# Final gate and final-norm tail re-split into uneven token segments, with new output layout and slot assignment

A Trainium2 kernel in Tile, reviewed for correctness before it was run.

## The reference

~~~python
import jax, jax.numpy as jnp
from jax import lax
import numpy as np
D_MODEL = 2048
BATCH = 1
SEQ = 512
DEPTH = 1
DEC_BATCH = 8
DEC_SEQ = 8
PAST_LEN = 4096
PAGE_SIZE = 128
HEAD_DIM = 128
C_A = D_MODEL // 2
C_B = D_MODEL - C_A
H_A = C_A // HEAD_DIM
H_B = C_B // HEAD_DIM
CONV_A = 31
CHUNK = 128
FFN_CONV = 3
D_FF = ((8 * D_MODEL // 3 + 255) // 256) * 256
D_PLE = 256
EPS = 1e-6
kernel_name = "hybrid_conformer_gmlp_decoder_step"
def rmsnorm(x, g):
    x32 = x.astype(jnp.float32)
    y = x32 * lax.rsqrt(jnp.mean(x32 * x32, axis=-1, keepdims=True) + EPS)
    return (y * g.astype(jnp.float32)).astype(x.dtype)
def head_layernorm(x, n_heads, g, b):
    shp = x.shape
    xh = x.astype(jnp.float32).reshape(shp[:-1] + (n_heads, shp[-1] // n_heads))
    mu = jnp.mean(xh, axis=-1, keepdims=True)
    xc = xh - mu
    var = jnp.mean(xc * xc, axis=-1, keepdims=True)
    y = (xc * lax.rsqrt(var + EPS)).reshape(shp)
    return (y * g.astype(jnp.float32) + b.astype(jnp.float32)).astype(x.dtype)
def causal_dwconv(x_ext, w, bias):
    c = x_ext.shape[-1]
    out = lax.conv_general_dilated(
        x_ext, w[:, None, :].astype(x_ext.dtype), window_strides=(1,), padding='VALID',
        dimension_numbers=('NWC', 'WIO', 'NWC'), feature_group_count=c)
    return out + bias.astype(out.dtype)
def chunk_spatial_gate(u, v, w_s, b_s):
    bsz, t, c = v.shape
    lc = min(t, CHUNK)
    n = -(-t // lc)
    pad = n * lc - t
    vp = jnp.pad(v, ((0, 0), (0, pad), (0, 0))).reshape(bsz, n, lc, H_B, HEAD_DIM)
    mask = jnp.tril(jnp.ones((lc, lc), dtype=bool))
    w = jnp.where(mask, w_s[:, :lc, :lc], 0).astype(v.dtype)
    mixed = jnp.einsum('hts,bnshd->bnthd', w, vp)
    mixed = mixed + b_s[:, :lc].T.astype(v.dtype)[None, None, :, :, None]
    mixed = mixed.reshape(bsz, n * lc, c)[:, :t]
    return u * mixed
def layer(x, p, conv_hist, ffn_hist, g_mix, w_in, w_dw_a, b_dw_a, g_ln_a, b_ln_a,
          g_ln_v, b_ln_v, w_s, b_s, w_out, g_ffn, w_up, w_dw_f, b_dw_f, w_down,
          g_ple, w_ple_gate, w_ple_proj):
    t = x.shape[1]
    h = rmsnorm(x, g_mix)
    z = h @ w_in
    a_val = z[..., :C_A]
    a_gate = z[..., C_A:2 * C_A]
    u = z[..., 2 * C_A:2 * C_A + C_B]
    v = z[..., 2 * C_A + C_B:]
    a = a_val * jax.nn.sigmoid(a_gate)
    a_ext = jnp.concatenate([conv_hist.astype(a.dtype), a], axis=1)
    a_out = jax.nn.silu(head_layernorm(causal_dwconv(a_ext, w_dw_a, b_dw_a), H_A, g_ln_a, b_ln_a))
    new_conv_hist = a_ext[:, -(CONV_A - 1):]
    u = jax.nn.gelu(u)
    v_n = head_layernorm(jax.nn.gelu(v), H_B, g_ln_v, b_ln_v)
    b_out = chunk_spatial_gate(u, v_n, w_s, b_s)
    last_start = ((t - 1) // CHUNK) * CHUNK
    chunk_v = v_n[:, last_start:]
    x = x + jnp.concatenate([a_out, b_out], axis=-1) @ w_out
    up = rmsnorm(x, g_ffn) @ w_up
    up_ext = jnp.concatenate([ffn_hist.astype(up.dtype), up], axis=1)
    upc = causal_dwconv(up_ext, w_dw_f, b_dw_f)
    x = x + (jax.nn.silu(upc[..., :D_FF]) * upc[..., D_FF:]) @ w_down
    new_ffn_hist = up_ext[:, -(FFN_CONV - 1):]
    gate = jax.nn.sigmoid(rmsnorm(x, g_ple) @ w_ple_gate)
    x = x + gate * (p @ w_ple_proj)
    return x, new_conv_hist, new_ffn_hist, chunk_v
def setup_inputs(seed: int = 0) -> dict:
    key = jax.random.key(seed)
    ks = jax.random.split(key, 32)
    f32 = jnp.float32
    nrm = lambda k, shp, s: jax.random.normal(k, shp, f32) * s
    return {
        "x_prompt": nrm(ks[0], (BATCH, SEQ, D_MODEL), 1.0),
        "x_sample": nrm(ks[1], (DEC_BATCH, DEC_SEQ, D_MODEL), 1.0),
        "p_prompt": nrm(ks[2], (DEPTH, BATCH, SEQ, D_PLE), 1.0),
        "p_sample": nrm(ks[3], (DEPTH, DEC_BATCH, DEC_SEQ, D_PLE), 1.0),
        "state_conv_a": nrm(ks[4], (DEPTH, DEC_BATCH, CONV_A - 1, C_A), 0.5),
        "state_ffn_conv": nrm(ks[5], (DEPTH, DEC_BATCH, FFN_CONV - 1, 2 * D_FF), 1.0),
        "g_mix": 1.0 + nrm(ks[6], (DEPTH, D_MODEL), 0.1),
        "w_in": nrm(ks[7], (DEPTH, D_MODEL, 2 * C_A + 2 * C_B), D_MODEL ** -0.5),
        "w_dw_a": nrm(ks[8], (DEPTH, CONV_A, C_A), CONV_A ** -0.5),
        "b_dw_a": nrm(ks[9], (DEPTH, C_A), 0.02),
        "g_ln_a": 1.0 + nrm(ks[10], (DEPTH, C_A), 0.1),
        "b_ln_a": nrm(ks[11], (DEPTH, C_A), 0.02),
        "g_ln_v": 1.0 + nrm(ks[12], (DEPTH, C_B), 0.1),
        "b_ln_v": nrm(ks[13], (DEPTH, C_B), 0.02),
        "w_s": nrm(ks[14], (DEPTH, H_B, CHUNK, CHUNK), CHUNK ** -0.5),
        "b_s": nrm(ks[15], (DEPTH, H_B, CHUNK), 0.02),
        "w_out": nrm(ks[16], (DEPTH, C_A + C_B, D_MODEL), (C_A + C_B) ** -0.5),
        "g_ffn": 1.0 + nrm(ks[17], (DEPTH, D_MODEL), 0.1),
        "w_up": nrm(ks[18], (DEPTH, D_MODEL, 2 * D_FF), D_MODEL ** -0.5),
        "w_dw_f": nrm(ks[19], (DEPTH, FFN_CONV, 2 * D_FF), FFN_CONV ** -0.5),
        "b_dw_f": nrm(ks[20], (DEPTH, 2 * D_FF), 0.02),
        "w_down": nrm(ks[21], (DEPTH, D_FF, D_MODEL), D_FF ** -0.5),
        "g_ple": 1.0 + nrm(ks[22], (DEPTH, D_MODEL), 0.1),
        "w_ple_gate": nrm(ks[23], (DEPTH, D_MODEL, D_MODEL), D_MODEL ** -0.5),
        "w_ple_proj": nrm(ks[24], (DEPTH, D_PLE, D_MODEL), D_PLE ** -0.5),
        "g_final": 1.0 + nrm(ks[25], (D_MODEL,), 0.1),
    }
def reference(x_prompt, x_sample, p_prompt, p_sample, state_conv_a, state_ffn_conv,
              g_mix, w_in, w_dw_a, b_dw_a, g_ln_a, b_ln_a, g_ln_v, b_ln_v, w_s, b_s,
              w_out, g_ffn, w_up, w_dw_f, b_dw_f, w_down, g_ple, w_ple_gate, w_ple_proj,
              g_final):
    xp, xs = x_prompt, x_sample
    conv_p, conv_s, ffn_p, ffn_s, cv_p, cv_s = [], [], [], [], [], []
    for i in range(DEPTH):
        params = (g_mix[i], w_in[i], w_dw_a[i], b_dw_a[i], g_ln_a[i], b_ln_a[i],
                  g_ln_v[i], b_ln_v[i], w_s[i], b_s[i], w_out[i], g_ffn[i], w_up[i],
                  w_dw_f[i], b_dw_f[i], w_down[i], g_ple[i], w_ple_gate[i], w_ple_proj[i])
        hist_a0 = jnp.zeros((xp.shape[0], CONV_A - 1, C_A), xp.dtype)
        hist_f0 = jnp.zeros((xp.shape[0], FFN_CONV - 1, 2 * D_FF), xp.dtype)
        xp, ca, cf, cv = layer(xp, p_prompt[i], hist_a0, hist_f0, *params)
        conv_p.append(ca); ffn_p.append(cf); cv_p.append(cv)
        xs, ca, cf, cv = layer(xs, p_sample[i], state_conv_a[i], state_ffn_conv[i], *params)
        conv_s.append(ca); ffn_s.append(cf); cv_s.append(cv)
    y_prompt = rmsnorm(xp, g_final)
    y_sample = rmsnorm(xs, g_final)
    return (y_prompt, y_sample, jnp.stack(conv_p), jnp.stack(conv_s), jnp.stack(ffn_p),
            jnp.stack(ffn_s), jnp.stack(cv_p), jnp.stack(cv_s))
_drawn_inputs = setup_inputs
def setup_inputs(seed=0):
    import zlib
    import numpy as np
    out = dict(_drawn_inputs(seed))
    spreads = {}
    factors = {'b_dw_a': 3.487,
     'b_ln_a': 6.928,
     'b_ln_v': 2.774,
     'b_s': 5.907,
     'b_dw_f': 4.402,
     'g_ple': 3.654}
    for name, (base, spread) in spreads.items():
        noise = np.random.default_rng([zlib.crc32(name.encode()), seed]).standard_normal(out[name].shape)
        drawn = base * np.exp(spread * noise) if base else spread * noise
        out[name] = __import__('jax').numpy.asarray(drawn.astype(out[name].dtype))
    for name, factor in factors.items():
        out[name] = (out[name] * factor).astype(out[name].dtype)
    return out
~~~

## The kernel before

This version passed the check below.

Parts that the change does not touch are left out, as marked.

~~~python
from collections import deque
from contextlib import ExitStack
import concourse.bass as bass
import concourse.tile as tile
from concourse import mybir
from concourse._compat import with_exitstack
F32 = mybir.dt.float32
F32R = mybir.dt.float32r
AF = mybir.ActivationFunctionType
ALU = mybir.AluOpType
PSUM = bass.MemoryType.PSUM
P = 128
D = 2048
KT = D // P
SEQ = 512
DB, DS = 8, 8
HT = 288
TOK = 2 * HT
NA = 8
NB = 8
TAPS = 31
HIST = TAPS - 1
DFF = 5632
NF = DFF // P
DPLE = 256
EPS = 1e-6
EXT = DB * (2 + DS) + 2 + SEQ
RATE1, RATE2, RATE3 = 1.65, 1.7, 1.0
LAST = [14, 15]
LATE = [5, 6, 7]
LATER = [0, 1, NF - 1]
ORDER = [j for j in range(NF) if j not in LATER] + LATER
DOWN = [(False, ORDER[:6]), (True, ORDER[6:14]), (True, ORDER[14:22]), (True, ORDER[22:30]),
        (True, ORDER[30:38]), (False, ORDER[38:])]
RATE_D = [1.6, 0.33, 0.33, 0.33, 0.33, 0.0]
RATE_E = 0.6
PAUSE = [1.5, 4.0, 2.0, 2.0, 2.0, 2.0]
HGRP = 6
PRODS = [1, 6, 5, 7, 2, 4, 3]
VEC = {}
_n = 0
for _name, _w in (("g_mix", KT), ("w_dw_a", NA * TAPS), ("b_dw_a", NA), ("g_ln_a", NA), ("b_ln_a", NA),
                  ("g_ffn", KT), ("w_dw_f", 2 * NF * 3), ("b_dw_f", 2 * NF), ("g_ple", KT), ("g_final", KT)):
    VEC[_name] = _n
    _n += _w
NVEC = _n
UNIT = 8
SUB = 4
def plan():
    groups = []
    def add(phase, w, outs, ks):
        groups.append((phase, [(w, m) for m in outs], list(ks)))
    ks = range(KT)
    def gate(i):
        return NA + i
    def val(i):
        return i
    def vee(j):
        return 3 * NA + j
    def you(j):
        return 2 * NA + j
    add("mix", "w_in", [gate(0), val(0), gate(1)], ks)
    add("mix", "w_in", [val(1)], ks)
    for i in range(2, NA):
        add("mix", "w_in", [vee(i - 2)], ks)
        add("mix", "w_in", [you(i - 2)], ks)
        add("mix", "w_in", [gate(i)], ks)
        add("mix", "w_in", [val(i)], ks)
    add("mix", "w_in", [vee(NB - 2)], ks)
    add("mix", "w_in", [you(NB - 2)], ks)
    add("mix", "w_in", [vee(NB - 1), you(NB - 1)], ks)
    early = [k for k in range(KT) if k not in LATE]
    add("out", "w_out", [0, 1, 2], early)
    for m in range(3, KT):
        add("out", "w_out", [m], early)
    add("out2", "w_out", [0, 1, 2], LATE)
    for m in range(3, KT):
# ... lines 78 to 80 left out
    for j in range(NF):
        add("up", "w_up", [j, NF + j], ks)
    for c, (summed, js) in enumerate(DOWN):
        if summed:
            for m in range(0, KT, 4):
# ... lines 86 to 88 left out
        for m in range(3, KT):
            add(f"down{c}", "w_down", [m], js)
    add("ple", "w_ple_gate", [0, 1, 2], ks)
    for m in range(3, KT):
        if m not in LAST:
            add("ple", "w_ple_gate", [m], ks)
    for m in LAST:
        add("tail", "w_ple_gate", [m], ks)
    return groups
def weight_order():
    tiles, pieces = [], []
    for phase, outs, ks in plan():
        n = len(tiles)
        if phase == "up":
            (w, a), (_, b) = outs
# ... lines 104 to 106 left out
        elif phase.startswith("quad"):
            w, m = outs[0]
            for row, odd in ((0, 0), (1, 0), (1, 1), (0, 1)):
                tiles += [(w, k, m + 2 * pair + row) for pair in range(2) for k in ks[odd::2]]
            pieces += [(n // UNIT, prod, half) for prod in PRODS for half in range(2)]
        else:
            tiles += [(w, k, m) for k in ks for w, m in outs]
            for s in range(-(-n // SUB), -(-len(tiles) // SUB)):
                pieces.append((s * SUB // UNIT, s % 2))
    assert len(tiles) % UNIT == 0
    return tiles, pieces
@with_exitstack
def trunk_kernel(ctx: ExitStack, tc: tile.TileContext, A, O):
    nc = tc.nc
    groups = plan()
    order, pieces = weight_order()
    n_w = len(order)
    pool = ctx.enter_context(tc.tile_pool(name="sb", bufs=1))
    psum = ctx.enter_context(tc.tile_pool(name="ps", bufs=1, space=PSUM))
    dram = ctx.enter_context(tc.tile_pool(name="dram", bufs=1, space=bass.MemoryType.DRAM))
    def tl(shape, tag, name, bufs=1, dt=F32):
        return pool.tile(shape, dt, tag=tag, name=name, bufs=bufs)
    def tmp(name, shape=(P, 2, HT)):
        return tl(list(shape), "t", name, bufs=6)
    raws, parts = {}, {}
    early = [k for k in range(KT) if k not in LATE]
    TAGS = ([f"{n}{k}" for k in early for n in ("xh", "xl")] + [f"hd{n}" for n in range(12)]
            + [f"res{k}" for k in range(KT - 2)] + [f"{n}{k}" for k in LATE[:2] for n in ("xh", "xl")])
    SPARE = [f"xh{LATE[2]}", f"xl{LATE[2]}", f"res{KT - 2}", f"res{KT - 1}"]
    by_kind = {n: [TAGS[7 * q + n] for q in range(KT // 2)] for n in range(7)}
    HOMES = deque(x for n in (2, 3, 4, 0, 1, 5, 6) for x in by_kind[n])
    STAGE = [HOMES.pop() for _ in range(6)]
    LAST_W, LAST_Y = [], []
    def load_unit(u):
        if u in raws or u * UNIT >= n_w:
            return
        t = tl([P, UNIT * P], "raw", f"raw{u}", bufs=5)
        if u == 0:
            nc.sync.dma_start(t[:, : SUB * P], A["wstream"][u][:, : SUB * P])
            nc.sync.dma_start(t[:, SUB * P :], A["wstream"][u][:, SUB * P :])
        else:
            nc.sync.dma_start(t, A["wstream"][u])
        raws[u] = t
    sums = {}
    NEEDS = {1: 2, 6: 2, 5: 2, 7: 2, 2: 3, 4: 3, 3: 3}
    def quarter(u, n, half):
        return raws[u + n][:, half * SUB * P : (half + 1) * SUB * P]
    def add_up(s):
        if s in added or s >= len(pieces) or len(pieces[s]) == 2:
            return
        added.add(s)
# ... lines 158 to 160 left out
        x, y = (SPARE[half], f"sx{u}_{half}"), (SPARE[2 + half], f"sy{u}_{half}")
        add = lambda out, a, b: nc.vector.tensor_tensor(out=out, in0=a, in1=b, op=ALU.add)
        if prod == 6:
            sums["x", half] = tl([P, SUB * P], *x)
# ... lines 165 to 177 left out
    def prepare(s):
        if s in parts or s >= len(pieces):
            return
        for a in range(s, s + 3):
            add_up(a)
        p = pieces[s]
        if len(p) == 2:
            for a in range(4):
                load_unit(p[0] + a)
# ... lines 187 to 189 left out
        else:
            src = quarter(p[0], {1: 0, 2: 3, 4: 2}[p[1]], p[2])
        spare = s - (len(pieces) - 4)
        if spare < 0:
            h = tl([P, SUB * P], "wh", f"wh{s}", bufs=4, dt=F32R)
            l = tl([P, SUB * P], "wl", f"wl{s}", bufs=4, dt=F32R)
        else:
            h = tl([P, SUB * P], LAST_W[2 * spare], f"wh{s}", dt=F32R)
            l = tl([P, SUB * P], LAST_W[2 * spare + 1], f"wl{s}", dt=F32R)
        nc.scalar.activation(h, src, AF.Copy)
        nc.vector.tensor_tensor(out=l, in0=src, in1=h.bitcast(F32), op=ALU.subtract)
        parts[s] = (h, l)
    at = {"tile": 0}
    def weights(i=None):
        n = at["tile"] if i is None else at["tile"] + i
        s = n // SUB
        for a in range(s, s + (4 if s >= 3 else 2)):
            prepare(a)
        if i is None:
            at["tile"] += 1
        h, l = parts[s]
# ... lines 211 to 215 left out
    def v(name, i):
# ... lines 217 to 219 left out
        return vec[:, c : c + 1]
    xh, xl = {}, {}
    def split_in(k, src, scale, tags=None):
        tags = tags or (f"xh{k}", f"xl{k}")
        h = tl([P, 2, HT], tags[0], f"xh{k}", dt=F32R)
        l = tl([P, 2, HT], tags[1], f"xl{k}", dt=F32R)
        if scale is None:
            nc.scalar.activation(h, src, AF.Copy)
            nc.vector.tensor_tensor(out=l, in0=src, in1=h.bitcast(F32), op=ALU.subtract)
        else:
            nc.scalar.activation(h, src, AF.Copy, scale=scale)
            nc.vector.scalar_tensor_tensor(out=l, in0=src, scalar=scale, in1=h.bitcast(F32),
                                           op0=ALU.mult, op1=ALU.subtract)
        xh[k], xl[k] = h, l
    ss = {}
    def add_square(src, first):
        if first:
            ss["t"] = tl([P, 2, HT], "ssq", "ssq")
            tc.keep_in_program_order(nc.scalar.activation(ss["t"], src, AF.Square))
        else:
            q = tmp("sq")
            tc.keep_in_program_order(nc.scalar.activation(q, src, AF.Square))
            nc.vector.tensor_tensor(out=ss["t"], in0=ss["t"], in1=q, op=ALU.add)
    def misc(shape, name):
        return psum.tile(shape, F32, tag="misc", name=name, bufs=2)
    def rms():
        r = tl([P, 2, HT], "r", "r")
        for h in range(2):
            ps = misc([P, HT], "rps")
            nc.tensor.matmul(ps, ones_d, ss["t"][:, h, :], start=True, stop=True)
            nc.scalar.activation(r[:, h, :], ps, AF.Sqrt, bias=eps_t)
            nc.vector.reciprocal(r[:, h, :], r[:, h, :])
        return r
    warm = tl([P, 1], "early", "warm", bufs=2)
    nc.vector.memset(warm, 1.0)
    nc.scalar.activation(warm, warm, AF.Square)
    x0 = []
    for k in range(KT):
        x0.append(tl([P, 2, HT], f"res{k}", f"x0_{k}"))
        nc.sync.dma_start(x0[k], A["xT"][k])
        if k in (0, 1, 2, 9, 13):
            load_unit({9: 3, 13: 4}.get(k, k))
    nc.sync.dma_start(vec, A["vecs"][:, KT:])
    ones_d = tl([P, P], "ones_d", "ones_d")
    nc.gpsimd.memset(ones_d, 1.0 / D)
    eps_t = tl([P, 1], "eps", "eps_t")
    nc.gpsimd.memset(eps_t, EPS)
# ... lines 267 to 277 left out
    def load_mixing():
        for q in range(2):
            t = tl([P, 4, P], f"hd{q}", f"wsT{q}")
            nc.sync.dma_start(t, A["wsT"][:, 4 * q : 4 * q + 4, :])
            nc.gpsimd.affine_select(out=t, in_=t, pattern=[[0, 4], [1, P]], compare_op=ALU.is_ge,
                                    fill=0.0, base=0, channel_multiplier=-1)
# ... lines 284 to 286 left out
        for b in range(DB):
            nc.sync.dma_start(wsb[b * DS : (b + 1) * DS, :, b * DS : (b + 1) * DS], A["wsT"][0:DS, :, 0:DS])
        nc.gpsimd.affine_select(out=wsb, in_=wsb, pattern=[[0, NB], [1, DB * DS]], compare_op=ALU.is_ge,
                                fill=0.0, base=0, channel_multiplier=-1)
        wsT.append(wsb)
        for n, (name, tag) in enumerate((("b_s", 3), ("g_ln_v", 5), ("b_ln_v", 7))):
            rows[name] = []
            for q in range(2):
                t = tl([P, 4, P], f"hd{tag + q}", f"{name}{q}")
                nc.sync.dma_start(t, A[name][4 * q : 4 * q + 4, :].rearrange("(o h) c -> o h c", o=1)
                                    .to_broadcast([P, 4, P]))
                rows[name].append(t)
    def row(name, h):
# ... lines 300 to 306 left out
    def deal():
        state["credit"] += state["rate"]
        if chain:
            take(chain)
        while (urgent or todo) and state["credit"] > 0:
            take(urgent or todo)
        if not (urgent or todo):
            state["credit"] = min(state["credit"], 0.0)
    def settle(done):
        while not done():
            take(urgent or chain or todo)
        state["credit"] = max(state["credit"], 0.0)
    def halves(ap):
        return ap.rearrange("p (a b) -> p a b", a=2)
    def seqs(ap):
        return ap.rearrange("p a (b c) -> p a b c", c=DS)
    res, mix = {}, {}
    held = {}
    r = {}
    def gate_done(i, z):
        g = tmp(f"ag{i}")
        nc.vector.tensor_tensor(out=g, in0=z, in1=r["t"], op=ALU.mult)
        nc.scalar.activation(g, g, AF.Sigmoid)
        nc.vector.tensor_tensor(out=g, in0=g, in1=r["t"], op=ALU.mult)
        held["gate", i] = g
    def val_done(i, acc):
        settle(lambda: i < 3 or i - 3 in mix)
        g = held.pop(("gate", i))
        ep = tl([P, HIST + SEQ], f"hd{9 + i % 3}", f"ep{i}")
        es = tl([P, DB, HIST + DS], "es", f"es{i}", bufs=3)
        nc.gpsimd.memset(ep[:, :HIST], 0.0)
        tc.keep_in_program_order(nc.gpsimd.dma_start(es[:, :, :HIST], A["histA"][i]))
        nc.vector.tensor_tensor(out=halves(ep[:, HIST:]), in0=acc[:, :, :256], in1=g[:, :, :256], op=ALU.mult)
        nc.vector.tensor_tensor(out=es[:, :, HIST:].rearrange("p (a b) c -> p a b c", a=2),
                                in0=seqs(acc[:, :, 256:HT]), in1=seqs(g[:, :, 256:HT]), op=ALU.mult)
        nc.gpsimd.dma_start(O["conv_a_prompt"][i], ep[:, SEQ:])
        nc.gpsimd.dma_start(O["conv_a_sample"][i], es[:, :, DS:])
# ... lines 344 to 463 left out
    x1_d = [dram.tile([P, 2, HT], F32, tag=f"x1d{m}", name=f"x1d{m}") for m in range(KT)]
    proj_d = [dram.tile([P, 2, HT], F32, tag=f"pjd{m}", name=f"pjd{m}") for m in range(KT)]
    hid_d = [dram.tile([P, 2, HT], F32, tag=f"hid{j}", name=f"hidd{j}") for j in range(NF)]
    up_d = {m: dram.tile([P, 2, HT], F32, tag=f"upd{m}", name=f"upd{m}") for j in LATER for m in (j, NF + j)}
    sums_x = []
    def sum_in(q):
        def scaled():
            g = []
            for n in range(2):
# ... lines 473 to 518 left out
    def conv_f(j, m, z):
        box = {}
        def scaled():
            hist, last, s = rows_of(j)
            s += m // NF
# ... lines 524 to 577 left out
    def fetch(c):
        summed, js = DOWN[c]
        if summed:
            parts = [fetch_two(c, j) for j in zip(js[::2], js[1::2])]
            n = min(len(parts), len(HOMES) // 7)
        else:
            parts = [fetch_hidden(j) for j in js]
            n = len(parts)
        steps = [parts[0][0], (PAUSE[c], lambda: None)]
        for i in range(len(parts)):
            rest = parts[i][1](grab(c, 7 if summed else 2)) if i < n else []
            steps += rest[:1] + [load for load, _ in parts[i + 1 : i + 2]] + rest[1:]
        return steps, lambda: [f for _, rest in parts[n:] for f in rest(grab(c, 7))]
    def fetch_two(c, j):
        box = []
        def load():
            for m, tag in ((j[0], "cv"), (j[1], "vn")):
                box.append(tl([P, 2, HT], tag, f"hq{m}", bufs=2))
                nc.scalar.dma_start(box[-1], hid_d[m])
        return (0.0, load), lambda tags: sum_steps(lambda: box, tags, f"h{j[0]}", sums_h.setdefault(c, []))
    def fetch_hidden(j):
        box = []
        def load():
            box.append(tmp(f"hq{j}"))
            nc.sync.dma_start(box[0], hid_d[j])
        return (0.0, load), lambda tags: [(0.7, lambda: split_hidden(j, tags, box[0]))]
    sums_h = {}
    def sub(out, x, y):
        nc.vector.tensor_tensor(out=out, in0=x, in1=y, op=ALU.subtract)
    later = {}
    def down_four(c, ms):
        ones, sixes, fives = (psum.tile([P, 2, 512], F32, tag="acc", name=f"acc{c}_{ms[0]}_{n}", bufs=3)
# ... lines 610 to 615 left out
        for prod in PRODS:
            on = prod not in (1, 6, 5)
            if ms[-1] == KT - 1 and prod == 7:
                state["rate"] = RATE_E
                HOMES.extend(homes[c][7 * n + kind] for kind in (2, 3, 4) for n in range(len(sums_h[c])))
                homes[c] = [homes[c][7 * n + kind] for kind in (0, 1, 5, 6) for n in range(len(sums_h[c]))]
                todo.extend(later[c]())
            for pair in range(2):
                dst = place[prod][:, pair, :HT]
                for k, two in enumerate(sums_h[c]):
                    wh, wl = weights()
                    bh, bl = two[prod]
                    end = k == len(sums_h[c]) - 1
                    nc.tensor.matmul(dst, wh, bh, start=k == 0 and not on, stop=False, skip_group_check=on)
                    nc.tensor.matmul(dst, wh, bl, start=False, stop=False, skip_group_check=on)
                    nc.tensor.matmul(dst, wl, bh, start=False, stop=end, skip_group_check=on)
                deal()
            acc = place[prod][:, :, :HT]
# ... lines 634 to 651 left out
    def up_pair(j):
        ones, sixes, fives = (banks[n][:, 0, :HT] for n in range(3))
        place = {1: ones, 2: ones, 6: sixes, 7: sixes, 4: sixes, 5: fives, 3: fives}
        a = tl([P, 2, HT], "cv", f"ua{j}", bufs=2)
        b = tl([P, 2, HT], "vn", f"ub{j}", bufs=2)
        first = tl([P, HT], "q", f"uf{j}", bufs=2)
        u = tl([P, HT], "q", f"uu{j}", bufs=2)
        for prod in PRODS:
            if j == NF - 1 and prod == 7:
                state["rate"] = 0.8
                urgent.extend(fetch(0)[0])
            for k in range(KT // 2):
                wh, wl = weights()
                bh, bl = sums_x[k][prod]
                on = prod not in (1, 6, 5)
                nc.tensor.matmul(place[prod], wh, bh, start=k == 0 and not on, stop=False, skip_group_check=on)
                nc.tensor.matmul(place[prod], wh, bl, start=False, stop=False, skip_group_check=on)
                nc.tensor.matmul(place[prod], wl, bh, start=False, stop=k == KT // 2 - 1, skip_group_check=on)
                if k % SUB == SUB - 1:
                    deal()
# ... lines 672 to 687 left out
        else:
            todo.extend(convolve(j, lambda: (a, b)))
    x1s = {}
    def load_x1(m):
        if m < KT:
            x1s[m] = tmp(f"xs{m}")
            nc.sync.dma_start(x1s[m], x1_d[m])
    prev = None
    ple = {}
    state["rate"] = RATE1
    last_of, first_of = {}, {}
    for gi, (phase, outs, ks) in enumerate(groups):
        last_of[phase] = gi
        first_of.setdefault(phase, gi)
    n_down = f"down{len(DOWN) - 1}"
    x_tags = []
    pj = {}
    def load_proj(m):
        if m not in pj:
            pj[m] = tmp(f"pp{m}") if m in LAST else tl([P, 2, HT], "cv" if m % 2 else "vn", f"pp{m}", bufs=2)
            nc.sync.dma_start(pj[m], proj_d[m])
    for gi, (phase, outs, ks) in enumerate(groups):
        w0 = outs[0][0]
        final = gi == last_of[phase]
        if phase == "out" and prev == "mix":
            settle(lambda: not urgent and all(k in mix for k in ks))
            for k in ks:
                if k not in split_now:
                    split_in(k, mix[k], None)
        if phase == "out2" and prev == "out":
            settle(lambda: not (urgent or chain or todo))
            state["credit"], state["rate"] = 0.0, 1.75
            for k in ks:
                split_in(k, mix[k], None)
            r.clear()
            for k in range(DPLE // P):
                pt = tmp(f"p{k}")
                nc.sync.dma_start(pt, A["pT"][k])
                h = tl([P, 2, HT], "cv", f"ph{k}", bufs=2, dt=F32R)
                l = tl([P, 2, HT], "vn", f"pl{k}", bufs=2, dt=F32R)
                nc.scalar.activation(h, pt, AF.Copy)
                nc.vector.tensor_tensor(out=l, in0=pt, in1=h.bitcast(F32), op=ALU.subtract)
# ... lines 730 to 732 left out
        if phase == "up" and prev != "up":
            settle(lambda: not todo)
            state["credit"], state["rate"] = 0.0, 0.36
            for n in range(3):
                banks[n] = psum.tile([P, 2, 512], F32, tag="acc", name=f"acc_up{n}", bufs=3)
            rows_of(ORDER[0])
        if phase[:4] in ("down", "quad") and phase != prev:
            c = int(phase[4:])
            settle(lambda: not (urgent or c and todo))
            state["credit"], state["rate"] = 0.0, RATE_D[c]
            if c:
# ... lines 744 to 749 left out
            if phase == n_down:
                got = [HOMES.popleft() for _ in range(KT)]
                for m in range(KT):
                    res[m] = tl([P, 2, HT], got[m], f"x1r_{m}")
                    nc.gpsimd.dma_start(res[m], x1_d[m])
                free = [*HOMES, *STAGE, *SPARE]
                x_tags.extend(zip(free[::2], free[1::2]))
                LAST_W.extend(homes[c][:8])
                LAST_Y.extend(homes[c][8:])
        if phase == "ple" and prev != "ple":
            r["t"] = rms()
        if phase == "mix":
            state["rate"] = RATE3 if final else RATE1
        if phase == "out":
            state["rate"] = RATE3 if len(outs) == 3 else RATE2
        prev = phase
        if phase == "tail":
            break
        if phase == "up":
            j = outs[0][1]
            if j == 0:
                todo.append((0.0, lambda: load_x1(0)))
                for m in range(KT):
                    todo.append((0.0, lambda m=m: load_x1(m + 1)))
                    todo.append((0.7, lambda m=m: add_square(x1s.pop(m), m == 0)))
                todo.append((0.0, lambda: r.update(t=rms())))
            up_pair(j)
            continue
# ... lines 778 to 780 left out
        accs = [psum.tile([P, 2, 512], F32, tag="acc", name=f"acc{gi}_{n}", bufs=3) for n in range(len(outs))]
        xr = {}
        if phase == "out":
            for _, m in outs:
                xr[m] = tmp(f"xr{m}")
                nc.sync.dma_start(xr[m], A["xT"][m])
        if phase == "ple":
            for _, m in outs:
                load_proj(m)
        split_now = set()
        if gi == 0:
            prepare(0)
            split_in(0, x0[0], v("g_mix", 0))
            split_in(1, x0[1], v("g_mix", 1))
        for ki, k in enumerate(ks):
            if gi == 0 and k == 10:
                load_mixing()
            if w0 == "w_down":
                settle(lambda k=k: k in hid)
                bh, bl = hid[k]
            elif w0 == "w_ple_proj":
                bh, bl = ple[k]
            else:
                bh, bl = xh[k], xl[k]
            for n, (w, m) in enumerate(outs):
                wh, wl = weights()
                st, sp = ki == 0, ki == len(ks) - 1
                for h in range(2):
                    nc.tensor.matmul(accs[n][:, h, :HT], wh, bh[:, h, :], start=st, stop=False)
                for h in range(2):
                    nc.tensor.matmul(accs[n][:, h, :HT], wh, bl[:, h, :], start=False, stop=False)
                for h in range(2):
                    nc.tensor.matmul(accs[n][:, h, :HT], wl, bh[:, h, :], start=False, stop=sp)
                if at["tile"] % SUB == 0:
                    deal()
            if gi == 0:
                if k + 2 < KT:
                    split_in(k + 2, x0[k + 2], v("g_mix", k + 2))
                if k >= 2:
                    add_square(x0[k - 2], k == 2)
            if final and phase == "mix" and k in mix and k not in LATE:
                split_in(k, mix[k], None)
                split_now.add(k)
        first_gate = None
        if gi == 0:
            add_square(x0[KT - 2], False)
            add_square(x0[KT - 1], False)
            first_gate = tmp("ag_raw")
            nc.scalar.activation(first_gate, accs[0][:, :, :HT], AF.Copy)
            r["t"] = rms()
        for n, (w, m) in enumerate(outs):
            acc = accs[n]
            if w == "w_in":
                if m < NA:
                    val_done(m, acc)
                elif m < 2 * NA:
                    gate_done(m - NA, acc[:, :, :HT] if first_gate is None or n else first_gate)
                elif m < 3 * NA:
                    you_done(m - 2 * NA, acc)
                else:
                    vee_done(m - 3 * NA, acc)
            elif w == "w_out":
                if phase == "out":
                    res[m] = tl([P, 2, HT], f"res{m}", f"x1_{m}")
                    nc.vector.tensor_tensor(out=res[m], in0=acc[:, :, :HT], in1=xr[m], op=ALU.add)
                else:
                    nc.vector.tensor_tensor(out=res[m], in0=acc[:, :, :HT], in1=res[m], op=ALU.add)
                    nc.gpsimd.dma_start(x1_d[m], res[m])
                    if m % 2:
                        todo.extend(sum_in(m // 2))
            elif w == "w_down":
                if phase != n_down:
                    a = tl([P, 2, HT], STAGE[m % 4], f"o{phase}_{m}")
                    nc.scalar.activation(a, acc[:, :, :HT], AF.Copy)
                    nc.gpsimd.dma_start(x1_d[m], a, accum_op=ALU.add)
                else:
                    nc.vector.tensor_tensor(out=res[m], in0=acc[:, :, :HT], in1=res[m], op=ALU.add)
                    split_in(m, res[m], v("g_ple", m), x_tags[m])
                    add_square(res[m], m == 0)
            elif w == "w_ple_proj":
                tag = "pa" if m % 4 == 2 else "r" if m % 4 == 0 else "ssq" if m in (1, 5, 9) else None
                a = tl([P, 2, HT], tag, f"pa{m}") if tag else tmp(f"pa{m}")
                nc.scalar.activation(a, acc[:, :, :HT], AF.Copy)
                nc.gpsimd.dma_start(proj_d[m], a)
            else:
                g = tmp(f"pg{m}")
                nc.vector.tensor_tensor(out=g, in0=acc[:, :, :HT], in1=r["t"], op=ALU.mult)
                nc.scalar.activation(g, g, AF.Sigmoid)
                nc.vector.tensor_tensor(out=g, in0=pj[m], in1=g, op=ALU.mult)
                nc.vector.tensor_tensor(out=res[m], in0=res[m], in1=g, op=ALU.add)
                add_square(res[m], m == 0)
                if m >= 2:
                    load_proj(m + 1)
                if m + 1 in LAST:
                    for a in LAST:
                        load_proj(a)
    accs = {m: psum.tile([P, 2, 512], F32, tag="acc", name=f"acc_{m}", bufs=3) for m in LAST}
    gates = {m: tmp(f"pg{m}") for m in LAST}
    squares = {m: tmp(f"sq{m}") for m in LAST}
    def gate_half(m, h, then=None):
        acc = accs[m]
        for k in range(KT):
            wh, wl = weights(LAST.index(m) * KT + k)
            nc.tensor.matmul(acc[:, h, :HT], wh, xh[k][:, h, :], start=k == 0, stop=False)
            nc.tensor.matmul(acc[:, h, :HT], wh, xl[k][:, h, :], start=False, stop=False)
            nc.tensor.matmul(acc[:, h, :HT], wl, xh[k][:, h, :], start=False, stop=k == KT - 1)
            if k == 9 and then is not None:
                then()
        with tc.high_priority(offset=400):
            gate_rest(m, h, acc)
    def gate_rest(m, h, acc):
        g = gates[m][:, h, :]
        nc.vector.tensor_tensor(out=g, in0=acc[:, h, :HT], in1=r["t"][:, h, :], op=ALU.mult)
        sig[m, h] = nc.scalar.activation(g, g, AF.Sigmoid).ins
        p = pj[m][:, h, :]
        nc.vector.tensor_tensor(out=p, in0=g, in1=p, op=ALU.mult)
        x = res[m][:, h, :]
        nc.vector.tensor_tensor(out=x, in0=x, in1=p, op=ALU.add)
        nc.scalar.activation(squares[m][:, h, :], x, AF.Square)
        if m == LAST[-1]:
            early = tl([P, 1], "early", f"early{h}", bufs=2)
            nc.scalar.activation(early, squares[m][:, h, :1], AF.Sqrt)
    def finish_half(h):
        ps = misc([P, HT], "rps")
        nc.tensor.matmul(ps, ones_d, ss["t"][:, h, :], start=True, stop=False)
        for m in LAST:
            nc.tensor.matmul(ps, ones_d, squares[m][:, h, :], start=False, stop=m == LAST[-1])
        f = tl([P, HT], "q", f"rf{h}", bufs=2)
        with tc.high_priority(offset=400):
            root = nc.scalar.activation(f, ps, AF.Sqrt, bias=eps_t).ins
            nc.vector.reciprocal(f, f)
        with tc.issue_after(root):
            scale_half(1, rest if h == 0 else LAST)
        for q in range(KT // 2):
            if h == 0:
                y = tl([P, 2, HT], "cv" if q % 2 else "vn", f"y{h}_{q}", bufs=2)
                for k in range(2):
                    x = res[2 * q + k][:, h, :]
                    nc.vector.tensor_tensor(out=y[:, k, :], in0=x, in1=f, op=ALU.mult)
            else:
                y = scaled[q]
                nc.vector.tensor_tensor(out=y, in0=y, in1=f.unsqueeze(1).to_broadcast([P, 2, HT]), op=ALU.mult)
            nc.sync.dma_start(O["yT"][2 * q : 2 * q + 2, :, h, :].rearrange("k p t -> p k t"), y)
    scaled, sig = {}, {}
    def scale_half(h, ks):
        for k in ks:
            x = res[k][:, h, :]
            if h == 0:
                o = x
            else:
                if k % 2 == 0:
                    tag, bufs = (LAST_Y[k // 2], 1) if k < 8 else ("raw", 5) if k < 14 else ("cv", 2)
                    scaled[k // 2] = tl([P, 2, HT], tag, f"y1_{k // 2}", bufs=bufs)
                o = scaled[k // 2][:, k % 2, :]
            nc.scalar.activation(o, x, AF.Copy, scale=v("g_final", k))
    rest = range(KT - len(LAST))
    gate_half(LAST[0], 0)
    with tc.issue_after(sig[LAST[0], 0]):
        scale_half(0, rest)
    gate_half(LAST[1], 0)
    scale_half(0, LAST)
    gate_half(LAST[0], 1, lambda: finish_half(0))
    gate_half(LAST[1], 1)
    finish_half(1)
_OUTS = [("yT", (KT, P, 2, HT)), ("conv_a_prompt", (NA, P, HIST)), ("conv_a_sample", (NA, P, DB, HIST)),
         ("ffn_conv", (P, 2 * NF, DB + 1, 2)), ("chunk_v_prompt", (P, NB * P)), ("chunk_v_sample", (DB * DS, NB * P))]
def _tokens(prompt, sample):
    import numpy as np
    c = prompt.shape[-1]
    a = np.concatenate([prompt.reshape(2, 256, c), sample.reshape(2, 32, c)], axis=1)
    return np.ascontiguousarray(a.transpose(2, 0, 1)).reshape(c // P, P, 2, HT)
def kernel(**inputs):
    import numpy as np
    import concourse.bacc as _bacc
    import concourse.tile as _tile
    from concourse.bass_utils import run_bass_kernel_spmd as _run
    I = {k: np.asarray(a) for k, a in inputs.items()}
    W = {k: I[k][0] for k in ("w_in", "w_out", "w_up", "w_down", "w_ple_gate", "w_ple_proj")}
    stream = np.stack([W[w][k * P : (k + 1) * P, m * P : (m + 1) * P] for w, k, m in weight_order()[0]])
    n = stream.shape[0]
    stream = np.ascontiguousarray(stream.reshape(n // UNIT, UNIT, P, P).transpose(0, 2, 1, 3))
    def chan(a):
        a = a.reshape(a.shape[:-1] + (-1, P))
        a = np.moveaxis(a, (-1, -2), (0, 1))
        return a.reshape(P, -1)
    vecs = np.concatenate([chan(I[k][0]) if k != "g_final" else chan(I[k]) for k in VEC], axis=1)
    arrays = {
        "wstream": stream.reshape(n // UNIT, P, UNIT * P),
        "vecs": np.ascontiguousarray(vecs),
        "xT": _tokens(I["x_prompt"][0], I["x_sample"]),
        "pT": _tokens(I["p_prompt"][0, 0], I["p_sample"][0]),
        "wsT": np.ascontiguousarray(I["w_s"][0].transpose(2, 0, 1)),
        "b_s": np.ascontiguousarray(I["b_s"][0]),
        "g_ln_v": np.ascontiguousarray(I["g_ln_v"][0].reshape(NB, P)),
        "b_ln_v": np.ascontiguousarray(I["b_ln_v"][0].reshape(NB, P)),
        "histA": np.ascontiguousarray(I["state_conv_a"][0].transpose(2, 0, 1)).reshape(NA, P, DB, HIST),
    }
    hf = I["state_ffn_conv"][0].transpose(2, 0, 1).reshape(2, NF, P, DB, 2)[:, ORDER]
    arrays["histF"] = np.ascontiguousarray(hf.transpose(2, 1, 0, 3, 4)).reshape(P, 2 * NF, DB, 2)
    nc = _bacc.Bacc("TRN2", target_bir_lowering=False, num_devices=1, dynamic_dma_scratch_size=8192)
    A = {k: nc.dram_tensor(f"in_{k}", a.shape, F32, kind="ExternalInput").ap() for k, a in arrays.items()}
    O = {k: nc.dram_tensor(f"out_{k}", s, F32, kind="ExternalOutput").ap() for k, s in _OUTS}
    with _tile.TileContext(nc) as tc:
        trunk_kernel(tc, A, O)
    g = _run(nc, [{f"in_{k}": a for k, a in arrays.items()}], core_ids=[0]).results[0]
    g = {k: np.asarray(g[f"out_{k}"]) for k, _ in _OUTS}
    y = g["yT"].reshape(D, 2, HT).transpose(1, 2, 0)
    y_prompt = np.ascontiguousarray(y[:, :256]).reshape(1, SEQ, D)
    y_sample = np.ascontiguousarray(y[:, 256:]).reshape(DB, DS, D)
    cap = np.ascontiguousarray(g["conv_a_prompt"].reshape(NA * P, HIST).T)[None, None]
    cas = np.ascontiguousarray(g["conv_a_sample"].reshape(NA * P, DB, HIST).transpose(1, 2, 0))[None]
    f = g["ffn_conv"].reshape(P, NF, 2, DB + 1, 2)[:, np.argsort(ORDER)]
    f = f.transpose(3, 4, 2, 1, 0).reshape(DB + 1, 2, 2 * DFF)
    ffp = np.ascontiguousarray(f[DB:])[None]
    ffs = np.ascontiguousarray(f[:DB])[None]
    cvp = np.ascontiguousarray(g["chunk_v_prompt"])[None, None]
    cvs = np.ascontiguousarray(g["chunk_v_sample"]).reshape(1, DB, DS, NB * P)
    return y_prompt, y_sample, cap, cas, ffp, ffs, cvp, cvs
~~~

## The change

The tail, which finishes the last two gate columns and the final RMS norm, used to process two equal halves of 288 tokens. It now processes a first segment of 320 tokens and a second of 256, so that less work remains after the last matmul. Each segment gets its own output tensor laid out partition-first. Staging buffers move to slots that fit the new sizes, the last square moves to VectorE, the Sqrt table is warmed earlier, and the final stores are shared between the sync and scalar queues.

~~~diff
--- before.py
+++ after.py
@@ -26,8 +26,9 @@
 EPS = 1e-6
 EXT = DB * (2 + DS) + 2 + SEQ
 RATE1, RATE2, RATE3 = 1.65, 1.7, 1.0
 LAST = [14, 15]
+SEGS = [(0, 320), (320, TOK)]
 LATE = [5, 6, 7]
 LATER = [0, 1, NF - 1]
 ORDER = [j for j in range(NF) if j not in LATER] + LATER
 DOWN = [(False, ORDER[:6]), (True, ORDER[6:14]), (True, ORDER[14:22]), (True, ORDER[22:30]),
@@ -874,76 +875,83 @@
                 if m + 1 in LAST:
                     for a in LAST:
                         load_proj(a)
     accs = {m: psum.tile([P, 2, 512], F32, tag="acc", name=f"acc_{m}", bufs=3) for m in LAST}
-    gates = {m: tmp(f"pg{m}") for m in LAST}
-    squares = {m: tmp(f"sq{m}") for m in LAST}
-    def gate_half(m, h, then=None):
-        acc = accs[m]
+    gates = {m: tmp(f"pg{m}", (P, TOK)) for m in LAST}
+    squares = {m: tmp(f"sq{m}", (P, TOK)) for m in LAST}
+    scaled, sig = {}, {}
+    def of(t, n):
+        return t.rearrange("p a b -> p (a b)")[:, SEGS[n][0] : SEGS[n][1]]
+    def gate_seg(m, n, then=None):
+        acc = accs[m][:, n, : SEGS[n][1] - SEGS[n][0]]
         for k in range(KT):
             wh, wl = weights(LAST.index(m) * KT + k)
-            nc.tensor.matmul(acc[:, h, :HT], wh, xh[k][:, h, :], start=k == 0, stop=False)
-            nc.tensor.matmul(acc[:, h, :HT], wh, xl[k][:, h, :], start=False, stop=False)
-            nc.tensor.matmul(acc[:, h, :HT], wl, xh[k][:, h, :], start=False, stop=k == KT - 1)
-            if k == 9 and then is not None:
+            bh, bl = of(xh[k], n), of(xl[k], n)
+            nc.tensor.matmul(acc, wh, bh, start=k == 0, stop=False)
+            nc.tensor.matmul(acc, wh, bl, start=False, stop=False)
+            nc.tensor.matmul(acc, wl, bh, start=False, stop=k == KT - 1)
+            if k == 8 and then is not None:
                 then()
         with tc.high_priority(offset=400):
-            gate_rest(m, h, acc)
-    def gate_rest(m, h, acc):
-        g = gates[m][:, h, :]
-        nc.vector.tensor_tensor(out=g, in0=acc[:, h, :HT], in1=r["t"][:, h, :], op=ALU.mult)
-        sig[m, h] = nc.scalar.activation(g, g, AF.Sigmoid).ins
-        p = pj[m][:, h, :]
+            gate_rest(m, n, acc)
+    def gate_rest(m, n, acc):
+        a, b = SEGS[n]
+        g, q = gates[m][:, a:b], squares[m][:, a:b]
+        last = n and m == LAST[-1]
+        nc.vector.tensor_tensor(out=g, in0=acc, in1=of(r["t"], n), op=ALU.mult)
+        sig[m, n] = nc.scalar.activation(g, g, AF.Sigmoid).ins
+        if last:
+            warm = tl([P, 1], "early", "early", bufs=2)
+            nc.scalar.activation(warm, g[:, :1], AF.Sqrt)
+        p, x = of(pj[m], n), of(res[m], n)
         nc.vector.tensor_tensor(out=p, in0=g, in1=p, op=ALU.mult)
-        x = res[m][:, h, :]
         nc.vector.tensor_tensor(out=x, in0=x, in1=p, op=ALU.add)
-        nc.scalar.activation(squares[m][:, h, :], x, AF.Square)
-        if m == LAST[-1]:
-            early = tl([P, 1], "early", f"early{h}", bufs=2)
-            nc.scalar.activation(early, squares[m][:, h, :1], AF.Sqrt)
-    def finish_half(h):
-        ps = misc([P, HT], "rps")
-        nc.tensor.matmul(ps, ones_d, ss["t"][:, h, :], start=True, stop=False)
+        if last:
+            nc.vector.tensor_tensor(out=q, in0=x, in1=x, op=ALU.mult)
+        else:
+            nc.scalar.activation(q, x, AF.Square)
+    def finish_seg(n):
+        a, b = SEGS[n]
+        ps = misc([P, b - a], "rps")
+        nc.tensor.matmul(ps, ones_d, of(ss["t"], n), start=True, stop=False)
         for m in LAST:
-            nc.tensor.matmul(ps, ones_d, squares[m][:, h, :], start=False, stop=m == LAST[-1])
-        f = tl([P, HT], "q", f"rf{h}", bufs=2)
+            nc.tensor.matmul(ps, ones_d, squares[m][:, a:b], start=False, stop=m == LAST[-1])
+        f = factors[n]
         with tc.high_priority(offset=400):
             root = nc.scalar.activation(f, ps, AF.Sqrt, bias=eps_t).ins
             nc.vector.reciprocal(f, f)
         with tc.issue_after(root):
-            scale_half(1, rest if h == 0 else LAST)
+            scale_seg(1, LAST if n else rest)
         for q in range(KT // 2):
-            if h == 0:
-                y = tl([P, 2, HT], "cv" if q % 2 else "vn", f"y{h}_{q}", bufs=2)
+            if n == 0:
+                y = tl([P, 2, b - a], "raw", f"y{n}_{q}", bufs=5)
                 for k in range(2):
-                    x = res[2 * q + k][:, h, :]
-                    nc.vector.tensor_tensor(out=y[:, k, :], in0=x, in1=f, op=ALU.mult)
+                    nc.vector.tensor_tensor(out=y[:, k, :], in0=of(res[2 * q + k], n), in1=f, op=ALU.mult)
             else:
                 y = scaled[q]
-                nc.vector.tensor_tensor(out=y, in0=y, in1=f.unsqueeze(1).to_broadcast([P, 2, HT]), op=ALU.mult)
-            nc.sync.dma_start(O["yT"][2 * q : 2 * q + 2, :, h, :].rearrange("k p t -> p k t"), y)
-    scaled, sig = {}, {}
-    def scale_half(h, ks):
+                nc.vector.tensor_tensor(out=y, in0=y, in1=f.unsqueeze(1).to_broadcast([P, 2, b - a]), op=ALU.mult)
+            (nc.scalar if n and q % 2 else nc.sync).dma_start(O[f"y{n}"][:, 2 * q : 2 * q + 2, :], y)
+    def scale_seg(n, ks):
         for k in ks:
-            x = res[k][:, h, :]
-            if h == 0:
-                o = x
-            else:
+            x = o = of(res[k], n)
+            if n:
                 if k % 2 == 0:
-                    tag, bufs = (LAST_Y[k // 2], 1) if k < 8 else ("raw", 5) if k < 14 else ("cv", 2)
-                    scaled[k // 2] = tl([P, 2, HT], tag, f"y1_{k // 2}", bufs=bufs)
+                    tag, bufs = (LAST_Y[k // 2], 1) if k < 8 else ("cv" if k % 4 else "vn", 2)
+                    scaled[k // 2] = tl([P, 2, SEGS[1][1] - SEGS[1][0]], tag, f"y1_{k // 2}", bufs=bufs)
                 o = scaled[k // 2][:, k % 2, :]
             nc.scalar.activation(o, x, AF.Copy, scale=v("g_final", k))
     rest = range(KT - len(LAST))
-    gate_half(LAST[0], 0)
+    factors = [tl([P, b - a], tag, f"rf{n}", bufs=bufs)
+               for n, ((a, b), (tag, bufs)) in enumerate(zip(SEGS, (("pa", 1), ("q", 2))))]
+    gate_seg(LAST[0], 0)
     with tc.issue_after(sig[LAST[0], 0]):
-        scale_half(0, rest)
-    gate_half(LAST[1], 0)
-    scale_half(0, LAST)
-    gate_half(LAST[0], 1, lambda: finish_half(0))
-    gate_half(LAST[1], 1)
-    finish_half(1)
-_OUTS = [("yT", (KT, P, 2, HT)), ("conv_a_prompt", (NA, P, HIST)), ("conv_a_sample", (NA, P, DB, HIST)),
+        scale_seg(0, rest)
+    gate_seg(LAST[1], 0)
+    scale_seg(0, LAST)
+    gate_seg(LAST[0], 1, lambda: finish_seg(0))
+    gate_seg(LAST[1], 1)
+    finish_seg(1)
+_OUTS = [*((f"y{n}", (P, KT, b - a)) for n, (a, b) in enumerate(SEGS)), ("conv_a_prompt", (NA, P, HIST)), ("conv_a_sample", (NA, P, DB, HIST)),
          ("ffn_conv", (P, 2 * NF, DB + 1, 2)), ("chunk_v_prompt", (P, NB * P)), ("chunk_v_sample", (DB * DS, NB * P))]
 def _tokens(prompt, sample):
     import numpy as np
     c = prompt.shape[-1]
@@ -983,9 +991,10 @@
     with _tile.TileContext(nc) as tc:
         trunk_kernel(tc, A, O)
     g = _run(nc, [{f"in_{k}": a for k, a in arrays.items()}], core_ids=[0]).results[0]
     g = {k: np.asarray(g[f"out_{k}"]) for k, _ in _OUTS}
-    y = g["yT"].reshape(D, 2, HT).transpose(1, 2, 0)
+    y = np.concatenate([g[f"y{n}"] for n in range(len(SEGS))], axis=2)
+    y = np.ascontiguousarray(y.transpose(1, 0, 2)).reshape(D, 2, HT).transpose(1, 2, 0)
     y_prompt = np.ascontiguousarray(y[:, :256]).reshape(1, SEQ, D)
     y_sample = np.ascontiguousarray(y[:, 256:]).reshape(DB, DS, D)
     cap = np.ascontiguousarray(g["conv_a_prompt"].reshape(NA * P, HIST).T)[None, None]
     cas = np.ascontiguousarray(g["conv_a_sample"].reshape(NA * P, DB, HIST).transpose(1, 2, 0))[None]
~~~

## The check

The check is the build for the chip, then a run in the instruction-level simulator with its race detector on. The run must end, and the outputs must be finite and agree with the reference within bounds. The ways it can end:

A. it passes
B. a data race: two accesses to the same memory (SBUF, PSUM or DRAM) that nothing orders, a PSUM bank conflict among them
C. a semaphore race: a wait that different increments can meet, or an increment or clear that is not ordered with a wait and can change what the wait sees
D. deadlock or hang: instructions wait on each other for ever, whether the build finds the cycle, the simulator stops, or the run times out
E. NaN or inf turns up in an output or on the way
F. wrong values: finite, but they differ from the reference by more than the check allows
G. a read of memory that was never written or still holds another tile's data, or an access out of bounds
H. the build refuses the kernel: no space, an operand or instruction that the hardware rules do not allow, or a check of the builder such as low-precision accumulation
I. the chip stops the program with an error

## The review, before the run

**PSUM.** `accs[m]` is `[P, 2, 512]` fp32, so index `n` selects a whole 2 KiB bank.
- Segment 0 writes 320 columns of bank 0 and segment 1 writes 256 columns of bank 1. A `start=k == 0` in one segment therefore cannot clear the other's bits.
- `gate_rest` reads exactly the slice that `gate_seg` wrote.
- `misc([P, b - a], "rps")` is at most 1280 bytes, still one bank. The count stays 3·2 + 2 = 8 banks.
- The three `ps` matmuls form one group, with `start=True` on the first and `stop` on the last.

**Flat views.** `of` merges `(a b)` of contiguous `[P, 2, HT]` tiles: `xh`, `xl`, `r["t"]`, `ss["t"]`, `pj`, `res`.
- Columns 0–319 cross the old half boundary, but both halves of each source are written before the tail. `rms()` loops over both, and `add_square` covers the whole tile.
- `gates` and `squares` are now `(P, TOK)`, the same 2304 bytes. Each segment is written before it is read.

**Tag "t".** `pj[14]`, `pj[15]`, two gates and two squares make six tiles for `bufs=6`, as before.

**Tag "raw".** `y0_q` needs 2·320·4 = 2560 bytes and the slot holds 4096.
- Eight tiles share five slots. `y0_5` waits for the store of `y0_0`, which depends on earlier VectorE writes, so there is no cycle.
- The last weight units have been split into `parts` by the end of `gate_seg(LAST[1], 0)`, so no later `load_unit` competes.
- The second pass reuses the four `wh`/`wl` pieces and the four in `LAST_W`. It reads no `raw` tile.

**Tags "cv" and "vn".** For k = 8, 10, 12, 14, `"cv" if k % 4 else "vn"` gives vn, cv, vn, cv.
- That is two live tiles per tag with `bufs=2`, each 2048 bytes in slots of at least 2304 bytes.
- Their previous owners are `pp10` to `pp13`, which the gate phase has finished reading.
- `y0` no longer uses these tags, so holding `scaled[4..6]` until `finish_seg(1)` starves nobody.
- k < 8 uses `LAST_Y[0..3]`, as before.

**Factors.** `rf0` needs 1280 bytes and takes "pa" (2304 bytes), whose `pa{m}` tiles were stored to `proj_d` long before. `rf1` needs 1024 bytes and fits "q". No tag grows.

**Ordering of in-place work.**
- `scale_seg(0, …)` overwrites `res` segment 0 only after the squares that read it are traced.
- `finish_seg(0)` is traced at k == 8 of the next segment, after `scale_seg(0, LAST)`, so `y0_7` sees scaled data.
- `scale_seg(1, rest)` fills `scaled[0..6]`. `scale_seg(1, LAST)` creates `scaled[7]` at k = 14 and fills its second row at k = 15.
- Tile generates the semaphores. `issue_after(root)` only orders ScalarE behind the Sqrt, and the Sqrt does not depend on those copies.

**Scalar-queue stores.** ScalarE's odd-q stores wait for VectorE products. Those need `f`, which needs the Sqrt that precedes them, so no loop forms. The DRAM regions are disjoint.

**Early Sqrt.** It reads `g[:, :1]` after the Sigmoid wrote it, and its input is finite and positive. `q = x*x` on VectorE is numerically equivalent to Square.

**Host layout.** `y0` is (128, 16, 320) and `y1` is (128, 16, 256). Concatenating on axis 2 gives 576, and `transpose(1, 0, 2)` then `reshape(D, 2, HT)` restores channel order and the flat token order of `_tokens`. `SEGS` and `TOK` exist before `_OUTS`.

**Operand rules.** Moving sizes of 320 and 256 are under 512, and the F32R dtype survives the view. The VectorE operands are full-partition, with one PSUM input at most.

The place that deserves the least trust is the slot exchange between `raw`, `cv`, `vn` and `pa`. Some code using those tags is left out, but the counts above close.

A 93%, B 1%, C 0.5%, D 2%, E 0.5%, F 1%, G 0.5%, H 1.3%, I 0.2%.

Forecast: A

## The result

The version passed the check. It also gave the right result on a Trainium2 chip.

## Why

The run passed in the simulator and gave the right result on the chip. The broken variants below were not run.

**Columns across the old half boundary.** Segment 0 is flat columns 0–319, which is all 288 of half 0 and 32 of half 1. Every source goes through one view, `t.rearrange("p a b -> p (a b)")[:, SEGS[n][0] : SEGS[n][1]]`, so weights' partners, `r["t"]`, `pj`, `res` and `ss["t"]` stay on the same tokens. All of these are complete tiles before the tail. Leaving any one of them indexed by half would have paired different tokens or mismatched shapes.

**PSUM.** `accs[m][:, n, : SEGS[n][1] - SEGS[n][0]]` gives each segment its own 512-column bank, with 320 and 256 columns used. The Trainium skill's page "PSUM — Partial Sum Buffer" says that a group's first matmul clears written-bits over the whole bank, and that one output may not exceed a bank. Separate banks satisfy both rules and let VectorE read segment 0 while TensorE fills segment 1. A flat 576-column accumulator would not fit one bank.

**Slots and their sizes.** `y0_q` is 2·320·4 = 2560 bytes.
- The old tags "cv" and "vn" are 2304 bytes where shown, so keeping them would have widened at least the two "cv" slots. Whether there was room is not shown.
- The "raw" slot is `UNIT * P` floats, 4096 bytes, so it holds the tile.
- `rf0` is 1280 bytes against 1152 for a `[P, HT]` tile in "q"; it goes to "pa", where the shown tiles are 2304 bytes.
- `rf1` is 1024 bytes and stays in "q".

**Slot turnover.** Eight `y0` tiles share five "raw" slots.
- The tail's 32 weight tiles form eight pieces. `weights` calls `prepare` up to three pieces ahead, so when `gate_seg(LAST[1], 0)` starts at its first piece, the last of the eight is requested. All raw units are therefore written before `y0` in code order.
- The second pass finds every piece in `parts`: four in the "wh"/"wl" slots and four in `LAST_W`.
- A sixth `y0` tile waits for the first tile's store, and that store waits for earlier VectorE products.
- `scaled[4]` and `scaled[6]` take the two "vn" slots, and `scaled[5]` and `scaled[7]` the two "cv" slots. They are released only by their stores in `finish_seg(1)`. Had `y0` stayed in those tags, its even tiles would have waited for those late stores.

**In-place residuals.** `scale_seg(0, LAST)` follows both segment-0 gates in code, so the gated sum and the square come before the multiplication by `g_final`. Placed before `gate_seg(LAST[1], 0)`, it would have added the gate to an already scaled residual. The accesses would have been ordered and the values finite but wrong.

**ScalarE stores.** In `finish_seg(1)` the code order is the Sqrt, the `scale_seg` copies, then per q the VectorE product and its store. An odd store on ScalarE waits for a product whose ScalarE inputs, the Sqrt and the copies, stand earlier. Nothing earlier waits on one of these ScalarE stores.

**Host layout.** Each `y{n}` output is `(P, KT, b - a)`. Concatenation on axis 2 gives 576 tokens, and `transpose(1, 0, 2)` before `reshape(D, 2, HT)` restores channel order k·128 + p. Without the transpose the channels would be permuted.

The evidence does not show whether the new split is faster. It does not cover other seeds either, and left-out code that uses the same tags was not visible.

## On a chip

The Trainium skill's page "ScalarE: Activation LUTs" calls the sqrt budget loose. For this version the chip run settles that the result was right on the inputs it ran. Any gain in time is settled by nothing shown.

## The review in hindsight

The forecast was right. The deciding step was the slot exchange, counted rather than assumed: "`y0_q` needs 2·320·4 = 2560 bytes and the slot holds 4096", together with "`y0` no longer uses these tags, so holding `scaled[4..6]` until `finish_seg(1)` starves nobody". Tracing where the last weight units are prepared closed the other half of the argument.

One step was thinner than it should have been. On the ScalarE stores the review says "Those need `f`, which needs the Sqrt that precedes them, so no loop forms". The product for q = 7 also needs `scaled[7]`, which ScalarE itself fills in `scale_seg(1, LAST)`. The conclusion holds because `with tc.issue_after(root):` and its copies stand before the store loop in the code, but that line was not used for this point.

## What to carry to other kernels

When a tile changes width, recompute its bytes against the slot of its tag, and list which other tiles hold that tag and until which last access, a store included. When a split moves off a natural boundary, check that every operand uses the same flat view and that accumulation groups that are open at the same time and both start do not share a PSUM bank and quadrant. When stores move to a compute engine's queue, list everything that the stored value needs from that same engine and confirm that it comes earlier in the code. For a new output layout, follow one index through the host's transpose and reshape.
